# A change to a kernel

A Trainium2 kernel in raw Bass. Each change is traced through the code before it is run; then its result is given, and at the end why.

## The inputs

From the reference program:

~~~python
D_MODEL = 1024
BATCH = 1
SEQ = 512
DEPTH = 1
EPS = 1e-6
D_MIX = D_MODEL
GLA_HEADS = 4
GLA_DK = 64
GLA_DV = 128
GLA_WIDTH = GLA_HEADS * GLA_DV
GLA_QK_WIDTH = GLA_HEADS * GLA_DK
GLA_GATE_RANK = 16
GLA_GATE_NORMALIZER = 16.0
GLA_CHUNK = 64
SSD_HEADS = 8
SSD_HEAD_DIM = 64
SSD_WIDTH = SSD_HEADS * SSD_HEAD_DIM
SSD_GROUPS = 2
SSD_STATE = 64
SSD_CONV = 4
SSD_CHUNK = 128
SSD_BC_WIDTH = SSD_GROUPS * SSD_STATE
SSD_CONV_DIM = SSD_WIDTH + 2 * SSD_BC_WIDTH
IN_SIZES = (GLA_QK_WIDTH, GLA_QK_WIDTH, GLA_WIDTH, GLA_GATE_RANK, GLA_WIDTH,
            SSD_WIDTH, SSD_CONV_DIM, SSD_HEADS)
IN_TOTAL = (2 * GLA_QK_WIDTH + 2 * GLA_WIDTH + GLA_GATE_RANK
            + SSD_WIDTH + SSD_CONV_DIM + SSD_HEADS)
PEER_HEADS = 8
PEER_KEYS = 128
PEER_EXPERTS = PEER_KEYS * PEER_KEYS
PEER_TOPK = 16
PEER_DQ = 256
PEER_HALF = PEER_DQ // 2
PEER_BLOCK = 128
DEPTH_2 = 2
CHUNK = 64
N_A_LAYERS = DEPTH_2 // 2
N_B_LAYERS = DEPTH_2 - N_A_LAYERS
GMLP_BLOCK = 128
LN_EPS = 1e-5
def setup_inputs(seed=0):
    out = dict(first_inputs(seed))
    for name, value in second_inputs(seed + 1).items():
        if name != "x":
            out[name + "_2"] = value
    return out
def setup_inputs(seed=0):
    import zlib
    import numpy as np
    out = dict(_drawn_inputs(seed))
    spreads = {}
    factors = {'gla_norm_w': 3.313,
     'a_ln_b_2': 6.16,
     'ssd_conv_b': 3.333,
     'ssd_norm_w': 4.134,
     'norm_ffn_w': 3.382}
    for name, (base, spread) in spreads.items():
        noise = np.random.default_rng([zlib.crc32(name.encode()), seed]).standard_normal(out[name].shape)
        drawn = base * np.exp(spread * noise) if base else spread * noise
        out[name] = jnp.asarray(drawn.astype(out[name].dtype))
    for name, factor in factors.items():
        out[name] = (out[name] * factor).astype(out[name].dtype)
    return out
~~~

## The kernel

This version passes the check below. Parts that the changes do not touch are left out, as marked.

~~~python
import numpy as np
import concourse.bass as bass
from concourse import mybir
from contextlib import ExitStack
F32 = mybir.dt.float32
F32R = mybir.dt.float32r
I32 = mybir.dt.int32
U32 = mybir.dt.uint32
ALU = mybir.AluOpType
ACT = mybir.ActivationFunctionType
AX = mybir.AxisListType
T = 512
WR = 4
EPS = 1e-6
LN_EPS = 1e-5
NEG = -3.0e38
COLS = {}
_n = 0
for _name, _k in (("mix", 8), ("ffn", 8), ("fin", 8), ("g2", 64), ("kv", 8), ("glab", 2), ("glan", 1),
                  ("cw", 24), ("cb", 6), ("dskip", 4), ("ssdn", 4), ("dtb", 1), ("alog", 1)):
    COLS[_name] = _n
    _n += _k
NVEC = _n
class Lane:
    def __init__(self, sem):
        self.sem, self.count, self.items = sem, 0, []
    def put(self, fns, after, sem=None, by=1):
        if sem is None:
            self.count += 1
            token = (self.sem, self.count)
        else:
            token = None
        self.items.append((fns, after, sem or self.sem, by))
        return token
    def emit(self, eng):
        seen = {}
        for fns, after, sem, by in self.items:
            for s, v in after:
                if seen.get(s.name, 0) < v:
                    seen[s.name] = v
                    eng.wait_ge(s, v)
            for fn in fns[:-1]:
                fn(eng)
            last = fns[-1]
            if last is not None:
                last(eng).then_inc(sem, by)
class Ring:
    def __init__(self, bufs):
        self.bufs, self.free, self.at = bufs, [[] for _ in bufs], 0
    def take(self):
        i = self.at % len(self.bufs)
        self.at += 1
        return i, self.bufs[i], list(self.free[i])
    def release(self, i, *tokens):
        self.free[i] = list(tokens)
def build_program(nc, A, out):
    ctx = ExitStack()
    def sb(name, shape, dt=F32, scope=None):
        return (scope or ctx).enter_context(nc.sbuf_tensor(name, shape, dt))
    def sem(name):
        return ctx.enter_context(nc.semaphore(name))
    pe_l, act_l, dve_l, pool_l, sp_l = (Lane(sem(n)) for n in ("s_pe", "s_act", "s_dve", "s_pool", "s_sp"))
    def pe(fns, *after):
        return pe_l.put(fns if isinstance(fns, list) else [fns], after)
    def act(fn, *after):
        return act_l.put([fn], after)
    def dve(fn, *after):
        return dve_l.put([fn], after)
    after_part = []
    def pool(fn, *after):
        t = pool_l.put([fn], (*after, *after_part))
        after_part.clear()
        return t
    def pool_part(fn, *after):
        t = pool(fn, *after, (pool_l.sem, pool_l.count))
        after_part.append(t)
        return t
    dma_counts = {}
    def dma(dst, src, s, *after, lane=None):
        (lane or sp_l).put([lambda e: e.dma_start(dst, src)], after, sem=s, by=16)
        dma_counts[s.name] = dma_counts.get(s.name, 0) + 16
        return s, dma_counts[s.name]
    def lasts():
        return [(l.sem, l.count) for l in (pe_l, act_l, dve_l, pool_l) if l.count]
    gA = nc.dram_tensor("gA_scratch", (128, 128, T), F32, kind="Internal").ap()
    gG = nc.dram_tensor("gG_scratch", (128, 128, T), F32, kind="Internal").ap()
    hT = sb("hT", [128, 8, T])
    Xh = sb("Xh", [128, 8, T], F32R)
    Xl = sb("Xl", [128, 8, T], F32R)
    wraw = sb("wraw", [128, 4, 1024])
    wh = sb("wh", [128, WR, 1024], F32R)
    wl = sb("wl", [128, WR, 1024], F32R)
    tmpb = sb("tmpb", [128, 4, T])
    sqb = sb("sqb", [128, 2, T])
    sqacc = sb("sqacc", [128, T])
    rsb = sb("rsb", [128, 3, T])
    rst4 = sb("rst4", [128, 3, 4])
    stdb = sb("stdb", [128, T])
    ident = sb("ident", [128, 128])
    ones = sb("ones", [128, 128])
    iota = sb("iota", [128, 128])
    vec = sb("vec", [128, NVEC])
    ps = [ctx.enter_context(nc.psum_tensor(f"ps{i}", [128, T], F32)) for i in range(8)]
    def col(name, i=0, lo=0, hi=128):
        c = COLS[name] + i
        return vec[lo:hi, c:c + 1]
    tmp = Ring([tmpb[:, i, :] for i in range(4)])
    sq = Ring([sqb[:, i, :] for i in range(2)])
    banks = Ring(ps)
    s_in = sem("s_in")
    d_vec = dma(vec[:, :], A["vec"], s_in)
    c0 = pool(lambda e: e.memset(ident[:, :], 0.0))
    c_ident = pool(lambda e: e.affine_select(out=ident[:, :], in_=ident[:, :], compare_op=ALU.not_equal, fill=1.0,
                                             base=0, pattern=[[-1, 128]], channel_multiplier=1), c0)
# ... lines 115 to 127 left out
    def load_tile():
        n = state["dma"]
        if n < len(tiles):
            after = w_ready.get(n - 4, ())
            raw_ready[n] = dma(wraw[:, n % 4, :], tiles[n], wsem[n % 4], *after)
            state["dma"] += 1
    def split_tile():
        n = state["split"]
        if n >= len(tiles):
            return
        r, s = n % 4, n % WR
        free = w_used.get(n - WR, ())
        th = act(lambda e: e.activation(wh[:, s, :], wraw[:, r, :], ACT.Copy), raw_ready[n], *free)
        tl = pool(lambda e: e.tensor_tensor(wl[:, s, :], wraw[:, r, :], wh[:, s, :].bitcast(F32), ALU.subtract),
                  raw_ready[n], th, *free)
        w_ready[n] = (th, tl)
        state["split"] += 1
        load_tile()
    def next_tile():
        n = state["use"]
        state["use"] += 1
        return n, n % WR, w_ready[n]
    def tile_used(n, token):
        w_used[n] = (token,)
        split_tile()
    xt = A["xT"].rearrange("(c p) t -> p c t", p=128)
    htoks = []
    for i in range(4):
        if i == 1:
            load_tile()
            load_tile()
        htoks += [(dma(hT[:, 2 * i:2 * i + 2, :], xt[:, 2 * i:2 * i + 2, :], sem(f"s_x{i}")),)] * 2
    def three(o, ah, al, bh, bl, start, stop):
        return [lambda e: e.matmul(o, ah, bh, start=start, stop=False),
                lambda e: e.matmul(o, ah, bl, start=False, stop=False),
                lambda e: e.matmul(o, al, bh, start=False, stop=stop)]
    def linear(m_tiles, ready, evac, tiles_each=1, xh=None, xl=None, kcs=8, side=None, between=None, first=1, ring=None,
               late=None, warm=False):
        xh, xl, ring = xh or Xh, xl or Xl, ring or banks
        m, last, held = 0, None, []
        while m < m_tiles:
            group = first if m == 0 else 1
            if warm and m == m_tiles - 1:
                sqrt_next()
            bs = [ring.take() for _ in range(group)]
            for q in range(tiles_each):
                ws = [next_tile() for _ in range(group)]
                per = kcs // tiles_each
                for k in range(per):
                    kc = q * per + k
                    for (b, bank, free), (n, s, wtok) in zip(bs, ws):
                        last = pe(three(bank[:, :], wh[:, s, k * 128:(k + 1) * 128], wl[:, s, k * 128:(k + 1) * 128],
                                        xh[:, kc, :], xl[:, kc, :], kc == 0, kc == kcs - 1),
                                  *wtok, *free, *ready[kc])
                        if k == per - 1:
                            tile_used(n, last)
                    if between is not None:
                        between()
            held += [(m + i, b, bank, last) for i, (b, bank, free) in enumerate(bs)]
            m += group
            if late is not None and m < 4:
                continue
            if late is not None:
                late()
                late = None
            for i, b, bank, tok in held:
                ring.release(b, *evac(i, bank, tok))
                if side is not None:
                    side(i)
            held = []
        return last
    def linear_tok(ntiles, ready, evac, late=None):
        last = None
        for half in range(ntiles // 4):
            bs = [banks.take() for _ in range(4)]
            for q in range(4):
# ... lines 204 to 216 left out
        return last
    def split_x(c, src, tok, after, use_pool):
        th = act(lambda e: e.activation(Xh[:, c, :], src, ACT.Copy), tok, *after)
        eng = pool if use_pool else dve
        tl = eng(lambda e: e.tensor_tensor(Xl[:, c, :], src, Xh[:, c, :].bitcast(F32), ALU.subtract), th, tok, *after)
        return th, tl
    acc_free = []
    rs_used = [[], []]
    rs_count = [0]
    def sum_add(st, src, *toks):
        if not st:
            t = act(lambda e: e.activation(sqacc[:, :], src, ACT.Square), *toks, *acc_free)
            st.append(t)
            return t
        j, buf, free = sq.take()
        ts = act(lambda e: e.activation(buf, src, ACT.Square), *toks, *free)
        t = dve(lambda e: e.tensor_tensor(sqacc[:, :], sqacc[:, :], buf, ALU.add), ts, st[-1])
        sq.release(j, t)
        st.append(t)
        return ts
    def sum_done(st, scale, fixed=False, tokens=False):
        nonlocal acc_free
        i = 2 if fixed else rs_count[0] % 2
        used = [] if fixed else rs_used[i]
        rs = rsb[:, i, :]
        b, bank, free = banks.take()
# ... lines 243 to 261 left out
    RS, RS4, norm_tok = rsb[:, 2, :], rst4[:, 2, :], {}
    def stage_norm(st, tokens=False):
        def late():
            _, norm_tok["t"], _, norm_tok["t4"] = sum_done(st, 1.0 / 1024, fixed=True, tokens=tokens)
        return late
    def sqrt_next():
        act(lambda e: e.activation(warmb[:, :], epsc[:, :], ACT.Sqrt), c_eps)
    warmb = sb("warmb", [128, 1])
    epsc = sb("epsc", [128, 1])
    c_eps = pool(lambda e: e.memset(epsc[:, :], EPS))
    def fold(c, src, toks, w, i0, after):
        j, buf, free = tmp.take()
        t = dve(lambda e: e.tensor_scalar(buf, src[:, c, :], col(w, i0 + c), None, ALU.mult), d_vec, *toks, *free)
        r = split_x(c, buf, t, after, c > 0)
        tmp.release(j, *r)
        return r
    def norm_split(src, toks, w, i0, rs, tr, after):
        ready = []
        for c in range(8):
            j, buf, free = tmp.take()
            t = dve(lambda e, b=buf, c=c: e.scalar_tensor_tensor(out=b, in0=src[:, c, :], scalar=col(w, i0 + c),
                                                                 in1=rs, op0=ALU.mult, op1=ALU.mult),
                    tr, d_vec, *toks[c], *free)
            r = split_x(c, buf, t, after, c % 2 == 0)
            tmp.release(j, *r)
            ready.append(r)
        return ready
    def add_norm_fold(m, st, w, i0, htoks, after, w2=None, i2=0, tokens=False):
        rs, tr, _, _ = sum_done(st, 1.0 / 1024)
        new, ready = [], []
# ... lines 292 to 304 left out
    for _ in range(2):
        load_tile()
    ready, st = [], []
# ... lines 308 to 311 left out
    for _ in range(2):
# ... lines 313 to 335 left out
    misc_tok = []
    def scaled(dst, bank, tok, *after):
        return dve(lambda e: e.tensor_tensor(dst, bank[:, :], RS, ALU.mult), tok, norm_tok["t"], *after)
    def silu(dst, bank, tok):
        j, buf, free = tmp.take()
        t = scaled(buf, bank, tok, *free)
        t2 = act(lambda e: e.activation(dst, buf, ACT.Silu), t)
        tmp.release(j, t2)
        return t2, t
    def evac_in(m, bank, tok):
        if m == 0:
            misc_tok.append(scaled(misc[:, :], bank, tok))
            return misc_tok
        if m < 3:
            q_tok[m - 1] = scaled(qT[:, m - 1, :], bank, tok)
            return [q_tok[m - 1]]
        k_tok[m - 3] = scaled(kT[:, m - 3, :], bank, tok)
        return [k_tok[m - 3]]
# ... lines 354 to 373 left out
    linear(5, ready, evac_in, first=2, late=stage_norm(st, True))
    def evac_v(half, tc, bank, tok):
        v_tok[tc] = dve(lambda e: e.tensor_scalar(vt[:, tc, :], bank[:, :], RS4[:, tc:tc + 1], None, ALU.mult),
                        tok, norm_tok["t4"])
        return [v_tok[tc]]
# ... lines 379 to 465 left out
        def att_make(h):
            m, r = h // 2, 64 * (h % 2)
            b, bank, free = banks.take()
            t = pe([lambda e, c=c: e.matmul(bank[:, c * 128:(c + 1) * 128], kin[r:r + 64, m, c * 128:(c + 1) * 128],
                                            qT[r:r + 64, m, c * 128:(c + 1) * 128], start=True, stop=True)
                    for c in range(4)], kin_tok[m], qin_tok[m], *free)
            j, ab, af = attr.take()
            for c in range(4):
                cs = slice(c * 128, c * 128 + 128)
                t2 = dve(lambda e, cs=cs: e.copy_predicated(ab[:, cs], gmask[:, :], bank[:, cs]), t, t_gm, t_att0, *af)
            banks.release(b, t2)
            made[h] = (j, ab, t2)
# ... lines 478 to 527 left out
        cs = slice(c * 128, c * 128 + 128)
# ... lines 529 to 532 left out
    x_free = linear(14, ready, evac_rest, side=lambda m: next(steps, None))
    for _ in steps:
# ... lines 535 to 538 left out
    fence = lasts()
# ... lines 540 to 553 left out
    LT = sb("LT", [128, 4, T], scope=ssd)
# ... lines 555 to 560 left out
    b, bank, free = banks.take()
    fns = []
    for tc in range(4):
        for k, src in ((0, y), (1, acT)):
# ... lines 565 to 573 left out
        b, bank, free = banks.take()
# ... lines 575 to 585 left out
        b, bank, free = banks.take()
# ... lines 587 to 598 left out
        b, bank, free = banks.take()
# ... lines 600 to 605 left out
        b, bank, free = banks.take()
# ... lines 607 to 625 left out
        b, bank, free = banks.take()
# ... lines 627 to 669 left out
    def ssd_gate(m, t):
        obank = obs[m][1]
        t1 = dve(lambda e: e.scalar_tensor_tensor(out=xs[:, m, :], in0=xs[:, m, :], scalar=col("dskip", m),
                                                  in1=obank[:, :], op0=ALU.mult, op1=ALU.add), t)
        banks.release(obs[m][0], t1)
        yz_tok[m] = dve(lambda e: e.tensor_tensor(zs[:, m, :], zs[:, m, :], xs[:, m, :], ALU.mult), t1, z_tok[m])
    def ssd_norm(g):
        st = []
        for m in (2 * g, 2 * g + 1):
            sum_add(st, zs[:, m, :], yz_tok[m])
        rs, tr, _, _ = sum_done(st, 1.0 / 256)
        for m in (2 * g, 2 * g + 1):
            ja, ya, fa = tmp.take()
            t2 = dve(lambda e, m=m, ya=ya: e.scalar_tensor_tensor(
                out=ya, in0=zs[:, m, :], scalar=col("ssdn", m), in1=rs, op0=ALU.mult, op1=ALU.mult), tr, *fa)
            mix_ready[4 + m] = split_x(4 + m, ya, t2, [x_free], m % 2 == 0)
            tmp.release(ja, *mix_ready[4 + m])
# ... lines 687 to 697 left out
    fence = lasts()
# ... lines 699 to 702 left out
    def evac_add(m, bank, tok):
        new[m] = (dve(lambda e: e.tensor_tensor(hT[:, m, :], hT[:, m, :], bank[:, :], ALU.add), tok, *htoks[m]),)
        sum_add(st, hT[:, m, :], *new[m])
        return list(new[m])
    x_free = linear(8, [mix_ready[c] for c in range(8)], evac_add, first=2, warm=True)
    htoks = [new[m] for m in range(8)]
    rs, tr, _, _ = sum_done(st, 1.0 / 1024)
    ready = norm_split(hT, htoks, "ffn", 0, rs, tr, [x_free])
    peer = ExitStack()
    iT = sb("iT", [128, 3, T], scope=peer)
    gl = sb("gl", [128, 4, T], scope=peer)
    top = ExitStack()
    qb = sb("qb", [128, 2, T], scope=top)
    kb = sb("kb", [128, 16, 128], scope=top)
    sS = sb("sS", [128, 3, T], scope=top)
    sR = sb("sR", [128, 4, 128], scope=top)
    tv = sb("tv", [128, 4, 16, 16], scope=top)
    ti = sb("ti", [128, 4, 16, 16], U32, scope=top)
    tif = sb("tif", [128, 2, 16, 16], scope=top)
    cand = sb("cand", [128, 2, 256], scope=top)
    cand2 = sb("cand2", [128, 2, 256], scope=top)
    bs_ = sb("bs_", [128, 4, 8, 16], scope=top)
    bp = sb("bp", [128, 4, 8, 16], U32, scope=top)
    bab = sb("bab", [128, 2, 128], U32, scope=top)
    baf = sb("baf", [128, 2, 128], scope=top)
    oh16 = sb("oh16", [128, 2, 2048], scope=top)
    slot = sb("slot", [128, 2, 3, 128], scope=top)
    den = sb("den", [128, 8], scope=top)
    qbr = Ring([qb[:, i, :] for i in range(2)])
    ssr = Ring([sS[:, i, :] for i in range(3)])
    srr = Ring([sR[:, i, :] for i in range(4)])
    t_kb = dma(kb[:, :, :], A["keysT"].rearrange("m p k -> p m k"), sem("s_kb"), *fence)
    top_tok = {}
    pend = []
    def evac_q_late(m, bank, tok):
        i, qq, qf = qbr.take()
        t = act(lambda e: e.activation(qq, bank[:, :], ACT.Copy), tok, *qf, *fence)
        pend.append((m, i, qq, t))
        if len(pend) > 1:
            scores(*pend.pop(0))
        return [t]
    def scores(m, i, qq, t):
        b2, bank2, f2 = banks.take()
        t2 = pe([lambda e, tc=tc: e.matmul(bank2[:, tc * 128:(tc + 1) * 128], qq[:, tc * 128:(tc + 1) * 128], kb[:, m, :],
                                           start=True, stop=True) for tc in range(4)], t, t_kb, *f2)
        qbr.release(i, t2)
        js, ss, sf = ssr.take()
        t3 = act(lambda e: e.activation(ss, bank2[:, :], ACT.Copy), t2, *sf)
        banks.release(b2, t3)
        for tc in range(4):
            src = ss[:, tc * 128:(tc + 1) * 128]
            a8, b8 = tv[:, tc, m, 0:8], tv[:, tc, m, 8:16]
            ta = dve(lambda e, a8=a8, src=src: e.max(a8, src), t3, *fence)
# ... lines 756 to 763 left out
    linear(16, ready, evac_q_late, first=2)
    scores(*pend.pop(0))
    it_tok = {}
    tfr = {}
    def second_dve(tc):
        k2 = tc % 2
        prev = tfr.get(tc - 2, [])
        t_if = dve(lambda e: e.tensor_copy(tif[:, k2, :, :], ti[:, tc, :, :]), top_tok[15, tc], *prev)
        for h in range(8):
            c3 = cand[:, h % 2, :].rearrange("p (a b) -> p a b", b=16)
            cf, c2 = cand[:, h % 2, :], cand2[:, h % 2, :]
            a8, b8 = bs_[:, tc, h, 0:8], bs_[:, tc, h, 8:16]
            t = dve(lambda e, c3=c3, h=h: e.tensor_tensor(
                c3, tv[:, tc, 2 * h, :].unsqueeze(2).to_broadcast([128, 16, 16]),
                tv[:, tc, 2 * h + 1, :].unsqueeze(1).to_broadcast([128, 16, 16]), ALU.add), top_tok[15, tc])
            ta = dve(lambda e, a8=a8, cf=cf: e.max(a8, cf), t)
            dve(lambda e, a8=a8, cf=cf, h=h: e.max_index(bp[:, tc, h, 0:8], a8, cf), ta)
            tb = dve(lambda e, a8=a8, cf=cf, c2=c2: e.match_replace(c2, a8, cf, NEG), ta)
            tb = dve(lambda e, b8=b8, c2=c2: e.max(b8, c2), tb)
            tb = dve(lambda e, b8=b8, c2=c2, h=h: e.max_index(bp[:, tc, h, 8:16], b8, c2), tb)
        bflat = bp[:, tc, :, :].rearrange("p h k -> p (h k)")
        t1 = dve(lambda e: e.tensor_scalar(bab[:, 0, :], bflat, 4, None, ALU.logical_shift_right), tb)
        t2 = dve(lambda e: e.tensor_scalar(bab[:, 1, :], bflat, 15, None, ALU.bitwise_and), tb)
        t3 = dve(lambda e: e.tensor_copy(baf[:, :, :], bab[:, :, :]), t1, t2)
        for w in range(2):
            o4 = oh16[:, w, :].rearrange("p (h k a) -> p h k a", k=16, a=16)
            o3 = oh16[:, w, :].rearrange("p (s a) -> p s a", a=16)
            ta = dve(lambda e, o3=o3, w=w: e.tensor_tensor(
                o3, baf[:, w, :].unsqueeze(2).to_broadcast([128, 128, 16]),
                iota[:, 0:16].unsqueeze(1).to_broadcast([128, 128, 16]), ALU.is_equal), t3, c_iota)
            last = None
            tg = dve(lambda e, o4=o4, w=w: e.tensor_tensor(
                o4, o4, tif[:, k2, w:16:2, :].unsqueeze(2).to_broadcast([128, 8, 16, 16]), ALU.mult), ta, t_if)
            last = dve(lambda e, o3=o3, w=w: e.tensor_reduce(slot[:, k2, w, :], o3, AX.X, ALU.add), tg)
        b3 = bs_[:, tc, :, :]
        t = dve(lambda e: e.tensor_tensor(slot[:, k2, 2, :].rearrange("p (h k) -> p h k", k=16), b3,
                                          b3[:, :, 0:1].to_broadcast([128, 8, 16]), ALU.subtract), tb, *prev)
        tfr[tc] = [last]
        return t, last
    def second_exp(tc, t, last):
        k2 = tc % 2
        g = slot[:, k2, 2, :]
        g3 = g.rearrange("p (h k) -> p h k", k=16)
        t = act(lambda e: e.activation(g, g, ACT.Exp), t)
        t = dve(lambda e: e.tensor_reduce(den[:, :], g3, AX.X, ALU.add), t)
        t = dve(lambda e: e.reciprocal(den[:, :], den[:, :]), t)
        t = dve(lambda e: e.tensor_tensor(g3, g3, den[:, :].unsqueeze(2).to_broadcast([128, 8, 16]), ALU.mult), t)
        return t, last
    def second_transpose(tc, t, last):
        k2 = tc % 2
        b, bank, free = banks.take()
        t = pe([lambda e, w=w: e.transpose(bank[:, w * 128:(w + 1) * 128], slot[:, k2, w, :], ident[:, :])
                for w in range(3)], t, last, *free)
        t = act(lambda e: e.activation(iT[:, :, tc * 128:(tc + 1) * 128],
                                       bank[:, 0:384].rearrange("p (w t) -> p w t", w=3), ACT.Copy), t)
        banks.release(b, t)
        tfr[tc] = [t]
        it_tok[tc] = t
    gsc = {}
    def gate_setup():
        top_fence = lasts()
        top.close()
        gsc["s"] = ExitStack()
        gsc["gb"] = sb("gbuf", [128, 128, 128], scope=gsc["s"])
        oh = sb("oh", [128, 8, 2, 128], scope=gsc["s"])
        gsc["oh"] = Ring([oh[:, i, :, :] for i in range(8)])
        gsc["fence"] = top_fence
        gsc["store"] = []
        gsc["made"] = []
        gsc["sem"] = sem("s_g")
    def gate_make(tt):
        j, o, of = gsc["oh"].take()
        tc = tt // 128
        ta = dve(lambda e: e.tensor_scalar(o[:, 0, :], iota[:, :], iT[:, 0, tt:tt + 1], iT[:, 2, tt:tt + 1],
                                           ALU.is_equal, ALU.mult), it_tok[tc], *of, *gsc["fence"])
        tb = dve(lambda e: e.tensor_scalar(o[:, 1, :], iota[:, :], iT[:, 1, tt:tt + 1], None, ALU.is_equal),
                 it_tok[tc], *of)
        gsc["made"].append((tt, j, o, ta, tb))
    def gate_use():
        tt, j, o, ta, tb = gsc["made"].pop(0)
        gb, k, tl = gsc["gb"], tt % 4, tt % 128 - tt % 4
        if k == 0:
            gsc["bank"] = banks.take()
        b, bank, free = gsc["bank"]
        t = pe(lambda e: e.matmul(bank[:, k * 128:(k + 1) * 128], o[:, 0, :], o[:, 1, :], start=True, stop=True),
               ta, tb, *free)
        gsc["oh"].release(j, t)
        if k == 3:
            t = act(lambda e: e.activation(gb[:, :, tl:tl + 4].rearrange("p i t -> p t i"),
                                           bank[:, :].rearrange("p (t i) -> p t i", t=4), ACT.Copy),
                    t, *gsc["store"], *gsc["fence"])
            banks.release(b, t)
            gate_last["t"] = t
    s_ga = [sem(f"s_ga{i}") for i in range(4)]
    glr = Ring([gl[:, i, :] for i in range(4)])
    ga_store = {}
    gelu_pend = []
    def evac_u(m, bank, tok):
        i, g, gf = glr.take()
        t = act(lambda e: e.activation(g, bank[:, :], ACT.Gelu), tok, *gf, *fence)
        gelu_pend.append((m, i, g, t))
        if len(gelu_pend) > 1:
            store_u()
        return [t]
    def store_u():
        m, i, g, t = gelu_pend.pop(0)
        ga_store[m] = dma(gA[m, :, :], g, s_ga[i], t)
        glr.release(i, ga_store[m])
    plan = {}
    hold = {}
    for tc in range(4):
        plan.setdefault(6 + 7 * tc, []).append(("exp", tc))
        plan.setdefault(10 + 7 * tc, []).append(("tr", tc))
    for tc in range(4):
        for k in range(16):
            plan.setdefault(33 + 22 * tc + k, []).append(("gate", tc * 128 + k * 8))
        plan.setdefault(33 + 22 * tc + 16, []).append(("store", tc))
    for tc in range(4):
        hold[tc] = None
    gate_last = {}
    def side(m):
        for what, x in plan.get(m, ()):
            if what == "exp":
                hold[x] = second_exp(x, *second_dve(x))
            elif what == "tr":
                second_transpose(x, *hold[x])
                if x == 3:
                    gate_setup()
            elif what == "gate":
                for k in range(8):
                    gate_make(x + k)
            else:
                gv = gG.rearrange("b a t -> a b t")[:, :, x * 128:(x + 1) * 128]
                gsc["store"] = [dma(gv, gsc["gb"][:, :, :], gsc["sem"], gate_last["t"])]
        if m == 122:
            turn()
    s_la = [sem(f"s_la{i}") for i in range(4)]
    h_used, h_ready, l_free, l_ready, vst = {}, {}, {}, {}, {}
    def turn():
        vst["fence"] = lasts() + gsc["store"]
        gsc["s"].close()
        vst["scope"] = ExitStack()
        for name, n, dt in (("la", 4, F32), ("lg", 4, F32), ("Hh", 3, F32R), ("Hl", 3, F32R)):
            vst[name] = sb(name, [128, n, T], dt, scope=vst["scope"])
        for m in range(4):
            load_h(m)
        for m in range(3):
            make_h(m)
            load_h(m + 4)
    def load_h(m):
        i, la, lg = m % 4, vst["la"], vst["lg"]
        dma(la[:, i, :], gA[m, :, :], s_la[i], *l_free.get(m - 4, ()), *vst["fence"], ga_store[m])
        l_ready[m] = dma(lg[:, i, :], gG[m, :, :], s_la[i])
    def make_h(m):
        i, j = m % 4, m % 3
        la, lg, Hh, Hl = vst["la"], vst["lg"], vst["Hh"], vst["Hl"]
        t = dve(lambda e: e.tensor_tensor(la[:, i, :], la[:, i, :], lg[:, i, :], ALU.mult), l_ready[m])
        free = h_used.get(m - 3, ())
        th = act(lambda e: e.activation(Hh[:, j, :], la[:, i, :], ACT.Copy), t, *free)
        tl = dve(lambda e: e.tensor_tensor(Hl[:, j, :], la[:, i, :], Hh[:, j, :].bitcast(F32), ALU.subtract), th)
        h_ready[m] = (th, tl)
        l_free[m] = (th, tl)
    def between():
        if gsc.get("made"):
            gate_use()
    x_free = linear(128, ready, evac_u, side=side, between=between)
    while gelu_pend:
        store_u()
    acc = [banks.take() for _ in range(8)]
    Hh, Hl = vst["Hh"], vst["Hl"]
    def second(m, s, wtok, dc):
        cs = slice(dc * 128, dc * 128 + 128)
        return pe(three(acc[dc][1][:, :], wh[:, s, cs], wl[:, s, cs], Hh[:, m % 3, :], Hl[:, m % 3, :],
                        m == 0, m == 127), *wtok, *h_ready[m], *acc[dc][2])
    for m in range(125):
        n, s, wtok = next_tile()
        for dc in range(8):
            t = second(m, s, wtok, dc)
        h_used[m] = (t,)
        tile_used(n, t)
        make_h(m + 3)
        if m + 7 < 128:
            load_h(m + 7)
    sqrt_next()
    ws = [next_tile() for _ in range(3)]
    st = []
    for dc in range(8):
        for m, (n, s, wtok) in zip(range(125, 128), ws):
            t = second(m, s, wtok, dc)
            if dc == 7:
                tile_used(n, t)
        new[dc] = (dve(lambda e, dc=dc: e.tensor_tensor(hT[:, dc, :], hT[:, dc, :], acc[dc][1][:, :], ALU.add),
                       t, *htoks[dc]),)
        banks.release(acc[dc][0], *new[dc])
        sum_add(st, hT[:, dc, :], *new[dc])
    htoks = [new[m] for m in range(8)]
    fence = lasts()
    vst["scope"].close()
    peer.close()
    rs, tr, _, _ = sum_done(st, 1.0 / 1024)
    ready, st = [], []
    for c in range(8):
        t = dve(lambda e, c=c, rs=rs: e.scalar_tensor_tensor(out=hT[:, c, :], in0=hT[:, c, :], scalar=col("fin", c),
                                                             in1=rs, op0=ALU.mult, op1=ALU.mult), tr)
        new[c] = (t,)
        ready.append(fold(c, hT, new[c], "g2", 0, []))
    htoks = [new[c] for c in range(8)]
    for c in range(8):
# ... lines 972 to 984 left out
    v_toks, u_tok = {}, {}
    def evac_vn(half, tc, bank, tok):
        t = act(lambda e: e.activation(vn[:, tc, half * 512:(half + 1) * 512], bank[:, :], ACT.Gelu_apprx_tanh,
                                       scale=RS4[:, tc:tc + 1]), tok, norm_tok["t4"], *fence)
        v_toks[tc, half] = dve(lambda e: e.bn_stats(lnst[:, tc, half, :], vn[:, tc, half * 512:(half + 1) * 512]),
                               t, *fence)
        return [t]
    linear_tok(8, ready, evac_vn, late=stage_norm(st, True))
# ... lines 993 to 1005 left out
    def evac_u2(m, bank, tok):
        j, buf, free = tmp.take()
        t = dve(lambda e: e.tensor_tensor(buf, bank[:, :], RS, ALU.mult), tok, norm_tok["t"], *free)
        u_tok[m] = act(lambda e: e.activation(uT[:, m, :], buf, ACT.Gelu_apprx_tanh), t)
        tmp.release(j, u_tok[m])
        return [t]
    def gating(g):
        b, bank, free = banks.take()
        t = pe([lambda e, n=n: e.matmul(bank[:, n * 128:(n + 1) * 128], vn[:, n, g * 128:(g + 1) * 128],
                                        wsT[:, g, :], start=True, stop=True) for n in range(4)],
               *vtok.values(), t_ws, *free)
        t = dve(lambda e: e.tensor_tensor(
            mo[:, g, :].rearrange("p (n i) -> p n i", i=128), bank[:, :].rearrange("p (n i) -> p n i", i=128),
            lngb[:, 2, g * 128:(g + 1) * 128].unsqueeze(1).to_broadcast([128, 4, 128]), ALU.add), t, d_a)
        banks.release(b, t)
        gate_tok[g] = dve(lambda e: e.tensor_tensor(mo[:, g, :], mo[:, g, :], uT[:, g, :], ALU.mult), t, u_tok[g])
    def side_a(m):
        if m >= 2:
            gating(m - 2)
            if m == 7:
                gating(6)
    x_free = linear(8, ready, evac_u2, side=side_a)
    gating(7)
    ready = [split_x(g, mo[:, g, :], gate_tok[g], [x_free], g % 2 == 0) for g in range(8)]
    st = []
    def evac_mo(m, bank, tok):
        t = act(lambda e: e.activation(uT[:, m, :], bank[:, :], ACT.Copy), tok, gate_tok[m])
        return [t, sum_add(st, uT[:, m, :], t)]
    x_free = linear(8, ready, evac_mo, first=2, warm=True)
    htoks, ready, st = add_norm_fold(uT, st, "g2", 8, htoks, [x_free], "g2", 16)
    fence = lasts()
    ga.close()
    def ffn(layer, htoks, ready, st, fence, nxt, n0):
        late = stage_norm(st)
# ... lines 1040 to 1043 left out
        f_free, toks, st = [], {}, []
        for half in range(2):
            fr = {}
            def evac_up(m, bank, tok):
                j, b, free = tmp.take()
                t = act(lambda e: e.activation(b, bank[:, :], ACT.Relu), tok, *free)
                t2 = dve(lambda e: e.tensor_tensor(b, b, RS, ALU.mult), t, norm_tok["t"])
                t2 = dve(lambda e: e.tensor_tensor(b, b, b, ALU.mult), t2)
                th = dve(lambda e: e.tensor_copy(Fh[:, m, :], b), t2, *fence, *f_free)
                tl = dve(lambda e: e.tensor_tensor(Fl[:, m, :], b, Fh[:, m, :].bitcast(F32), ALU.subtract), th)
                tmp.release(j, tl)
                fr[m] = (th, tl)
                return [t]
            x_free = linear(16, ready, evac_up, first=2 - half, late=late if half == 0 else None)
            def evac_dn(m, bank, tok):
                if half == 0:
                    toks[m] = (act(lambda e: e.activation(fo[:, m, :], bank[:, :], ACT.Copy), tok, *fence),)
                else:
                    toks[m] = (dve(lambda e: e.tensor_tensor(fo[:, m, :], fo[:, m, :], bank[:, :], ALU.add),
                                   tok, *toks[m]),)
                    sum_add(st, fo[:, m, :], *toks[m])
                return list(toks[m])
            f_free = [linear(8, [fr[m] for m in range(16)], evac_dn, tiles_each=2, xh=Fh, xl=Fl, kcs=16,
                             warm=half == 1)]
        htoks, ready, st = add_norm_fold(fo, st, "g2", 32 * layer + 24, htoks, [x_free], nxt, n0)
        fence = lasts()
        sc.close()
        return htoks, ready, st, fence
    htoks, ready, st, fence = ffn(0, htoks, ready, st, fence, "kv", 0)
# ... lines 1073 to 1081 left out
    def evac_k(m, bank, tok):
        kt[m] = dve(lambda e: e.tensor_tensor(kTs[:, m, :], bank[:, :], RS, ALU.mult), tok, norm_tok["t"], *fence)
        return [kt[m]]
    linear(8, ready, evac_k, first=2, late=stage_norm(st, True))
    def evac_v2(half, tc, bank, tok):
        vtk[tc, half] = act(lambda e: e.activation(vs[:, tc, half * 512:(half + 1) * 512], bank[:, :], ACT.Copy,
                                                   scale=RS4[:, tc:tc + 1]), tok, norm_tok["t4"], *fence)
        return [vtk[tc, half]]
    x_free = linear_tok(8, ready, evac_v2)
    ready = [fold(c, hT, htoks[c], "g2", 32, [x_free]) for c in range(8)]
    def evac_q2(m, bank, tok):
        qt[m] = dve(lambda e: e.scalar_tensor_tensor(out=qTs[:, m, :], in0=bank[:, :], scalar=0.125, in1=RS,
                                                     op0=ALU.mult, op1=ALU.mult), tok, *fence)
        return [qt[m]]
    def part(*which):
        r = Ring([ps[i] for i in which])
        r.free = [banks.free[i] for i in which]
        return r
    sc_banks, tr_banks, o_banks, q_banks = part(0, 1, 2), part(3, 4), part(5), part(6, 7)
    s_b = [sem("s_b0"), sem("s_b1")]
    OFF = [0, 128, 384, 768]
    JOF = [0, 512, 896, 1152]
    bias_free = {}
    bias_tok = {}
    def load_bias(h):
        i = h % 2
        t = dma(bias[:, i, :], A["relb"][h, :, :], s_b[i], *bias_free.get(h - 2, ()), *fence)
        bias_tok[h] = pool_part(lambda e: e.memset(bias[0:64, i, 448:512], -1e30), t)
# ... lines 1110 to 1119 left out
        for I in range(4):
# ... lines 1121 to 1127 left out
        for I in range(4):
# ... lines 1129 to 1141 left out
    def att_exp(h):
        i, tn = h % 3, p_tok[h]
        for I in range(4):
            n = 128 * (I + 1)
            te = act(lambda e, n=n, I=I: e.activation(sc_[:, i, OFF[I]:OFF[I] + n], sc_[:, i, OFF[I]:OFF[I] + n],
                                                      ACT.Exp, bias=mx[:, i, 1, I:I + 1],
                                                      accum_out=mx[:, i, 2, I:I + 1]), tn)
        p_tok[h] = te
    def att_weights(h):
        i = h % 3
        tt = dve(lambda e: e.reciprocal(mx[:, i, 2, :], mx[:, i, 2, :]), p_tok[h])
        for I in range(4):
            n = 128 * (I + 1)
            p_tok[h] = dve(lambda e, n=n, I=I: e.tensor_scalar(
                sc_[:, i, OFF[I]:OFF[I] + n], sc_[:, i, OFF[I]:OFF[I] + n], mx[:, i, 2, I:I + 1], None, ALU.mult), tt)
    def att_step(h):
        i, ip, m, r = h % 3, h % 2, h // 2, 64 * (h % 2)
        free = h_free.get(h - 2, ())
        def trs(bank, o, J):
            return [lambda e, I=I: e.transpose(bank[:, o + (I - J) * 128:o + (I - J + 1) * 128],
                                               sc_[:, i, OFF[I] + J * 128:OFF[I] + (J + 1) * 128], ident[:, :])
                    for I in range(J, 4)]
# ... lines 1164 to 1193 left out
    def side_q(m):
        if m == 0:
            att_scores(0)
            att_exp(0)
            att_scores(1)
            att_exp(1)
            att_weights(0)
        else:
            att_step(2 * m - 2)
            att_step(2 * m - 1)
    x_free = linear(8, ready, evac_q2, side=side_q, ring=q_banks)
    ready = [split_x(c, qTs[:, c, :], at_tok[c], [x_free], True) for c in range(7)]
# ... lines 1206 to 1213 left out
    def evac_mo2(m, bank, tok):
        t = act(lambda e: e.activation(kTs[:, m, :], bank[:, :], ACT.Copy), tok, *after_att)
        return [t, sum_add(st, kTs[:, m, :], t)]
    x_free = linear(8, ready, evac_mo2, first=2, warm=True)
    htoks, ready, st = add_norm_fold(kTs, st, "g2", 40, htoks, [x_free], "g2", 48)
    fence = lasts()
    at.close()
    htoks, ready, st, fence = ffn(1, htoks, ready, st, fence, None, 0)
# ... lines 1222 to 1229 left out
        def body(eng, lane=lane):
            lane.emit(eng)
        reg(body)
    ctx.close()
def _tiles(w):
    k, m = w.shape
    return np.ascontiguousarray(w.reshape(k // 128, 128, m // 128, 128).transpose(2, 1, 0, 3)).reshape(
        -1, 128, k)
def _tiles_tok(w):
    k, m = w.shape
    return np.ascontiguousarray(w.reshape(4, 2, 128, m // 512, 512).transpose(3, 0, 2, 1, 4)).reshape(-1, 128, 1024)
def _up_down(up, down):
    u = _tiles(up).reshape(2, 16, 128, 1024)
    d = [_tiles(down[i * 2048:(i + 1) * 2048]).reshape(8, 128, 2, 1024).transpose(0, 2, 1, 3).reshape(16, 128, 1024)
         for i in range(2)]
    return u, d
def _layout(v):
# ... lines 1247 to 1249 left out
    at = np.cumsum([0, 256, 256, 512, 16, 512, 512, 768, 8])
    q, k, vv, gl, go, z, xbc, dt = (w[:, at[i]:at[i + 1]] for i in range(8))
    misc = np.zeros((1024, 128), np.float32)
    misc[:, 0:8] = dt
    misc[:, 32:48] = gl
    a["w_in"] = np.concatenate([_tiles(np.concatenate([misc, q, k], 1)), _tiles_tok(vv),
                                _tiles(np.concatenate([go, xbc, z], 1))], 0)
    a["w_out"] = _tiles(v["w_out"][0])
    a["w_q"] = _tiles(v["peer_w_query"][0])
    a["uT"] = np.ascontiguousarray(v["peer_u"][0].reshape(128, 128, 8, 128).transpose(1, 3, 2, 0)).reshape(
        128, 128, 1024)
    a["v"] = v["peer_v"][0]
    a["keysT"] = np.ascontiguousarray(v["peer_sub_keys"][0].reshape(16, 128, 128).transpose(0, 2, 1))
    a["w_gate2"] = v["gla_w_gate2"][0]
    wi = v["a_w_in_2"][0]
    a["a_in"] = np.concatenate([_tiles_tok(wi[:, 1024:]), _tiles(wi[:, :1024])], 0)
    a["a_out"] = _tiles(v["a_w_out_2"][0])
    for i in range(2):
        u, d = _up_down(v["w_up_2"][i], v["w_down_2"][i])
        a[f"up{i}"] = np.concatenate([u[0], d[0], u[1], d[1]], 0)
    a["w_k"] = _tiles(v["w_k_2"])
    a["w_v2"] = _tiles_tok(v["w_v_2"])
    a["w_q2"] = _tiles(v["b_w_q_2"][0])
    a["w_o2"] = _tiles(v["b_w_o_2"][0])
    a["wsT"] = np.ascontiguousarray(v["a_w_s_2"][0].transpose(2, 0, 1))
    rows = np.stack([v["a_ln_g_2"][0], v["a_ln_b_2"][0], v["a_b_s_2"][0].reshape(1024)], 0)
    a["rows"] = np.ascontiguousarray(np.broadcast_to(rows[None], (128, 3, 1024)))
    idx = np.clip(384 + np.arange(128)[:, None] - np.arange(512)[None, :], -256, 256) + 256
    a["relb"] = np.ascontiguousarray(v["b_rel_bias_2"][0][:, idx])
    def cols(x):
        return x.reshape(-1, 128).T
# ... lines 1281 to 1288 left out
def kernel(**inputs):
# ... lines 1290 to 1294 left out
    for name, a in laid.items():
        arrays[f"in_{name}"] = a
        aps[name] = nc.dram_tensor(f"in_{name}", a.shape, F32, kind="ExternalInput").ap()
    out = nc.dram_tensor("out_T", (1024, T), F32, kind="ExternalOutput").ap()
# ... lines 1299 to 1302 left out
~~~

## The check

Each version is built for the chip and then run in the instruction-level simulator with its race detector on. The run must end, and the outputs must be finite and agree with the reference within bounds. A version can fail by a data race, a semaphore race, a deadlock, NaN or inf, wrong values, a read of memory that it has not written, or a refusal by the build. The simulator fills memory that was never written with NaN and refuses most reads of bytes that still belong to an earlier tile. The race detector takes semaphore waits and drains, with what follows from them, as order. Queue order serves between TensorE's matmuls and transposes, except in the row-tile case below; on another engine it does not order a compute instruction's write after an earlier compute instruction's read, whatever the distance. It also counts as data races, when nothing orders them, two engines on one PSUM bank and 32-partition quadrant, reads included; two matmuls from different row tiles of one tiling mode into one bank and quadrant; and two Pool instructions in which different Q7 cores both read or both write the same 16 partitions, the cores being counted from each operand's start partition. A wait on an engine's compute instruction covers its earlier compute instructions. Most reads of SBUF or PSUM bytes last written under another tensor's name are refused, padding included.

## Change 1, to the kernel above

~~~diff
--- before.py
+++ after.py
@@ -11,6 +11,8 @@
 AX = mybir.AxisListType
 T = 512
 WR = 4
+SP = 64
+ND = T - SP
 EPS = 1e-6
 LN_EPS = 1e-5
 NEG = -3.0e38
@@ -82,8 +84,8 @@
         return s, dma_counts[s.name]
     def lasts():
         return [(l.sem, l.count) for l in (pe_l, act_l, dve_l, pool_l) if l.count]
-    gA = nc.dram_tensor("gA_scratch", (128, 128, T), F32, kind="Internal").ap()
-    gG = nc.dram_tensor("gG_scratch", (128, 128, T), F32, kind="Internal").ap()
+    gA = nc.dram_tensor("gA_scratch", (128, 128, ND), F32, kind="Internal").ap()
+    gG = nc.dram_tensor("gG_scratch", (128, 128, ND), F32, kind="Internal").ap()
     hT = sb("hT", [128, 8, T])
     Xh = sb("Xh", [128, 8, T], F32R)
     Xl = sb("Xl", [128, 8, T], F32R)
@@ -162,7 +164,7 @@
                 lambda e: e.matmul(o, ah, bl, start=False, stop=False),
                 lambda e: e.matmul(o, al, bh, start=False, stop=stop)]
     def linear(m_tiles, ready, evac, tiles_each=1, xh=None, xl=None, kcs=8, side=None, between=None, first=1, ring=None,
-               late=None, warm=False):
+               late=None, warm=False, t0=0):
         xh, xl, ring = xh or Xh, xl or Xl, ring or banks
         m, last, held = 0, None, []
         while m < m_tiles:
@@ -176,8 +178,9 @@
                 for k in range(per):
                     kc = q * per + k
                     for (b, bank, free), (n, s, wtok) in zip(bs, ws):
-                        last = pe(three(bank[:, :], wh[:, s, k * 128:(k + 1) * 128], wl[:, s, k * 128:(k + 1) * 128],
-                                        xh[:, kc, :], xl[:, kc, :], kc == 0, kc == kcs - 1),
+                        last = pe(three(bank[:, t0:T], wh[:, s, k * 128:(k + 1) * 128],
+                                        wl[:, s, k * 128:(k + 1) * 128], xh[:, kc, t0:T], xl[:, kc, t0:T],
+                                        kc == 0, kc == kcs - 1),
                                   *wtok, *free, *ready[kc])
                         if k == per - 1:
                             tile_used(n, last)
@@ -710,7 +713,10 @@
     ready = norm_split(hT, htoks, "ffn", 0, rs, tr, [x_free])
     peer = ExitStack()
     iT = sb("iT", [128, 3, T], scope=peer)
-    gl = sb("gl", [128, 4, T], scope=peer)
+    gl = sb("gl", [128, 4, ND], scope=peer)
+    idx = sb("idx", [128, 64], U32, scope=peer)
+    gsp = sb("gsp", [128, 64], scope=peer)
+    hid = sb("hid", [128, 64], scope=peer)
     top = ExitStack()
     qb = sb("qb", [128, 2, T], scope=top)
     kb = sb("kb", [128, 16, 128], scope=top)
@@ -728,6 +734,8 @@
     oh16 = sb("oh16", [128, 2, 2048], scope=top)
     slot = sb("slot", [128, 2, 3, 128], scope=top)
     den = sb("den", [128, 8], scope=top)
+    ef = sb("ef", [64, 128], scope=top)
+    eu = sb("eu", [64, 128], U32, scope=top)
     qbr = Ring([qb[:, i, :] for i in range(2)])
     ssr = Ring([sS[:, i, :] for i in range(3)])
     srr = Ring([sR[:, i, :] for i in range(4)])
@@ -809,6 +817,17 @@
         t = dve(lambda e: e.reciprocal(den[:, :], den[:, :]), t)
         t = dve(lambda e: e.tensor_tensor(g3, g3, den[:, :].unsqueeze(2).to_broadcast([128, 8, 16]), ALU.mult), t)
         return t, last
+    sp_tok = {}
+    def sparse_index(t, last):
+        ta = dve(lambda e: e.scalar_tensor_tensor(out=ef[:, :], in0=slot[0:64, 0, 0, :], scalar=128.0,
+                                                  in1=slot[0:64, 0, 1, :], op0=ALU.mult, op1=ALU.add), last)
+        ta = dve(lambda e: e.tensor_copy(eu[:, :], ef[:, :]), ta)
+        s_i = sem("s_idx")
+        for s in range(2):
+            rows, cs = slice(64 * s, 64 * s + 64), slice(64 * s, 64 * s + 64)
+            dma(idx[rows, :], eu[:, cs], s_i, ta, *fence)
+            sp_tok["idx"] = dma(gsp[rows, :], slot[0:64, 0, 2, cs], s_i, t, *fence)
+        tfr[0] = [sp_tok["idx"]]
     def second_transpose(tc, t, last):
         k2 = tc % 2
         b, bank, free = banks.take()
@@ -817,7 +836,7 @@
         t = act(lambda e: e.activation(iT[:, :, tc * 128:(tc + 1) * 128],
                                        bank[:, 0:384].rearrange("p (w t) -> p w t", w=3), ACT.Copy), t)
         banks.release(b, t)
-        tfr[tc] = [t]
+        tfr[tc] = [t, *(tfr[0] if tc == 0 else [])]
         it_tok[tc] = t
     gsc = {}
     def gate_setup():
@@ -860,7 +879,7 @@
     gelu_pend = []
     def evac_u(m, bank, tok):
         i, g, gf = glr.take()
-        t = act(lambda e: e.activation(g, bank[:, :], ACT.Gelu), tok, *gf, *fence)
+        t = act(lambda e: e.activation(g, bank[:, SP:T], ACT.Gelu), tok, *gf, *fence)
         gelu_pend.append((m, i, g, t))
         if len(gelu_pend) > 1:
             store_u()
@@ -875,16 +894,64 @@
         plan.setdefault(6 + 7 * tc, []).append(("exp", tc))
         plan.setdefault(10 + 7 * tc, []).append(("tr", tc))
     for tc in range(4):
-        for k in range(16):
-            plan.setdefault(33 + 22 * tc + k, []).append(("gate", tc * 128 + k * 8))
-        plan.setdefault(33 + 22 * tc + 16, []).append(("store", tc))
+        at0, toks = (33, 47, 69, 91)[tc], range(max(SP, tc * 128), tc * 128 + 128, 8)
+        for k, x in enumerate(toks):
+            plan.setdefault(at0 + k, []).append(("gate", x))
+        plan.setdefault(at0 + len(toks), []).append(("store", tc))
+    plan.setdefault(34, []).append(("rows", 0))
+    plan.setdefault(36, []).append(("rows", 1))
     for tc in range(4):
         hold[tc] = None
     gate_last = {}
+    xrow = sqb[:, :, :].rearrange("p a t -> p (a t)")
+    fetch = [tmpb[:, 2 * i:2 * i + 2, :].rearrange("p a t -> p (a t)") for i in range(2)]
+    s_f = [sem("s_f0"), sem("s_f1")]
+    row, fetched = {}, {}
+    def gather(dst, src, k, s, *after):
+        col_k = idx[:, k:k + 1]
+        pool_l.put([lambda e: e.indirect_dma_start(out=dst, out_offset=None, in_=src,
+                                                   in_offset=bass.IndirectOffsetOnAxis(ap=col_k, axis=0))],
+                   (sp_tok["idx"], *after), sem=s, by=16)
+        dma_counts[s.name] = dma_counts.get(s.name, 0) + 16
+        return s, dma_counts[s.name]
+    def row_sums():
+        row["tmp"] = [tmp.take() for _ in range(4)]
+        row["sq"] = [sq.take() for _ in range(2)]
+        free = [x for q in row["tmp"] + row["sq"] for x in q[2]]
+        x3 = fetch[0].rearrange("p (c t) -> p c t", t=128)
+        for s in range(2):
+            row["sum"] = dve(lambda e, s=s: e.tensor_tensor(
+                x3[:, :, 64 * s:64 * s + 64], Xh[:, :, 0:SP].bitcast(F32), Xl[:, :, 0:SP].bitcast(F32), ALU.add),
+                *free, *[t for r in ready for t in r])
+    def row_transposes():
+        x3 = fetch[0].rearrange("p (c t) -> p c t", t=128)
+        for half in range(2):
+            b, bank, free = banks.take()
+            t = pe([lambda e, c=c: e.transpose(bank[:, c * 128:(c + 1) * 128], x3[:, 4 * half + c, :], ident[:, :])
+                    for c in range(4)], row["sum"], *free)
+            row["x"] = act(lambda e: e.activation(xrow[:, half * 512:(half + 1) * 512], bank[:, :], ACT.Copy),
+                           t, row["sum"])
+            banks.release(b, row["x"])
+        row["t"] = t
+        for k in range(2):
+            fetched[k] = gather(fetch[k], A["un"], k, s_f[k], row["t"])
+    def row_dot(k):
+        g = fetch[k % 2]
+        row[k] = dve(lambda e: e.tensor_tensor_reduce(out=g, in0=g, in1=xrow, scale=1.0, scalar=0.0, op0=ALU.mult,
+                                                      op1=ALU.add, accum_out=hid[:, k:k + 1]), fetched[k], row["x"])
+        if k > 0 and k + 1 < 64:
+            fetched[k + 1] = gather(fetch[(k + 1) % 2], A["un"], k + 1, s_f[(k + 1) % 2], row[k - 1])
+        if k == 63:
+            for q in row["tmp"]:
+                tmp.release(q[0], row[k], row[k - 1])
+            for q in row["sq"]:
+                sq.release(q[0], row[k])
     def side(m):
         for what, x in plan.get(m, ()):
             if what == "exp":
                 hold[x] = second_exp(x, *second_dve(x))
+                if x == 0:
+                    sparse_index(*hold[x])
             elif what == "tr":
                 second_transpose(x, *hold[x])
                 if x == 3:
@@ -892,9 +959,14 @@
             elif what == "gate":
                 for k in range(8):
                     gate_make(x + k)
+            elif what == "rows":
+                (row_sums, row_transposes)[x]()
             else:
-                gv = gG.rearrange("b a t -> a b t")[:, :, x * 128:(x + 1) * 128]
-                gsc["store"] = [dma(gv, gsc["gb"][:, :, :], gsc["sem"], gate_last["t"])]
+                lo = max(SP, x * 128)
+                gv = gG.rearrange("b a t -> a b t")[:, :, lo - SP:(x + 1) * 128 - SP]
+                gsc["store"] = [dma(gv, gsc["gb"][:, :, lo - x * 128:128], gsc["sem"], gate_last["t"])]
+        if 40 <= m < 104:
+            row_dot(m - 40)
         if m == 122:
             turn()
     s_la = [sem(f"s_la{i}") for i in range(4)]
@@ -904,7 +976,10 @@
         gsc["s"].close()
         vst["scope"] = ExitStack()
         for name, n, dt in (("la", 4, F32), ("lg", 4, F32), ("Hh", 3, F32R), ("Hl", 3, F32R)):
-            vst[name] = sb(name, [128, n, T], dt, scope=vst["scope"])
+            vst[name] = sb(name, [128, n, ND], dt, scope=vst["scope"])
+        vst["vg"] = sb("vg", [128, 3, 1024], scope=vst["scope"])
+        vst["va"] = sb("va", [128, 1024], scope=vst["scope"])
+        vst["fold"] = sb("foldI", [128, 64], scope=vst["scope"])
         for m in range(4):
             load_h(m)
         for m in range(3):
@@ -926,16 +1001,41 @@
     def between():
         if gsc.get("made"):
             gate_use()
-    x_free = linear(128, ready, evac_u, side=side, between=between)
+    x_free = linear(128, ready, evac_u, side=side, between=between, t0=SP)
     while gelu_pend:
         store_u()
     acc = [banks.take() for _ in range(8)]
     Hh, Hl = vst["Hh"], vst["Hl"]
     def second(m, s, wtok, dc):
         cs = slice(dc * 128, dc * 128 + 128)
-        return pe(three(acc[dc][1][:, :], wh[:, s, cs], wl[:, s, cs], Hh[:, m % 3, :], Hl[:, m % 3, :],
+        return pe(three(acc[dc][1][:, SP:T], wh[:, s, cs], wl[:, s, cs], Hh[:, m % 3, :], Hl[:, m % 3, :],
                         m == 0, m == 127), *wtok, *h_ready[m], *acc[dc][2])
+    vg, va, foldI = vst["vg"], vst["va"], vst["fold"]
+    s_vg = [sem(f"s_vg{i}") for i in range(3)]
+    t = act(lambda e: e.activation(hid[:, :], hid[:, :], ACT.Gelu), row[63])
+    t_hid = dve(lambda e: e.tensor_tensor(hid[:, :], hid[:, :], gsp[:, :], ALU.mult), t, sp_tok["idx"])
+    t_fold = dve(lambda e: e.tensor_tensor(foldI[:, :], ident[:, 0:64], ident[:, 64:128], ALU.add),
+                 c_ident, *vst["fence"])
+    vsum, vgot = {}, {}
+    def v_get(k):
+        if k < 64:
+            vgot[k] = gather(vg[:, k % 3, :], A["v"], k, s_vg[k % 3], *vst["fence"],
+                             *([vsum[k - 3]] if k >= 3 else []))
+    def v_add(k):
+        if k == 0:
+            vsum[k] = dve(lambda e: e.tensor_scalar(va[:, :], vg[:, 0, :], hid[:, 0:1], None, ALU.mult),
+                          vgot[0], t_hid)
+        else:
+            vsum[k] = dve(lambda e: e.scalar_tensor_tensor(out=va[:, :], in0=vg[:, k % 3, :], scalar=hid[:, k:k + 1],
+                                                           in1=va[:, :], op0=ALU.mult, op1=ALU.add),
+                          vgot[k], vsum[k - 1])
+    v_get(0)
+    v_get(1)
     for m in range(125):
+        if m % 3 != 2 and 6 <= m < 6 + 96:
+            k = (m - 6) // 3 * 2 + (m - 6) % 3
+            v_get(k + 2)
+            v_add(k)
         n, s, wtok = next_tile()
         for dc in range(8):
             t = second(m, s, wtok, dc)
@@ -952,6 +1052,8 @@
             t = second(m, s, wtok, dc)
             if dc == 7:
                 tile_used(n, t)
+        t = pe(lambda e, dc=dc: e.matmul(acc[dc][1][:, 0:SP], va[:, dc * 128:(dc + 1) * 128], foldI[:, :],
+                                         start=True, stop=True), vsum[63], t_fold)
         new[dc] = (dve(lambda e, dc=dc: e.tensor_tensor(hT[:, dc, :], hT[:, dc, :], acc[dc][1][:, :], ALU.add),
                        t, *htoks[dc]),)
         banks.release(acc[dc][0], *new[dc])
@@ -1259,6 +1361,7 @@
     a["uT"] = np.ascontiguousarray(v["peer_u"][0].reshape(128, 128, 8, 128).transpose(1, 3, 2, 0)).reshape(
         128, 128, 1024)
     a["v"] = v["peer_v"][0]
+    a["un"] = v["peer_u"][0]
     a["keysT"] = np.ascontiguousarray(v["peer_sub_keys"][0].reshape(16, 128, 128).transpose(0, 2, 1))
     a["w_gate2"] = v["gla_w_gate2"][0]
     wi = v["a_w_in_2"][0]
~~~

### Trace

1. Hunks in order.
 - Constants `SP = 64`, `ND = 448`; DRAM scratch `gA`, `gG` shrink to 448 tokens.
 - `linear` gains `t0`; its matmuls use `bank[:, t0:T]`.
 - `gl` shrinks; `idx`, `gsp`, `hid` join `peer`; `ef`, `eu` join `top`.
 - `sparse_index` forms expert numbers and issues four DMAs on `s_idx`; `tfr[0]` carries that token.
 - `evac_u` reads `bank[:, SP:T]`; the plan gets new gate times and `rows` at 34 and 36.
 - `gather`, `row_sums`, `row_transposes`, `row_dot` reuse `tmpb` and `sqb`, take two banks, and use `s_f0`, `s_f1`.
 - `turn` adds `vg`, `va`, `foldI`; `v_get`/`v_add` fill `va` from `A["v"]` with `s_vg0..2`.
 - A last matmul writes `acc[dc][1][:, 0:SP]`; `_layout` adds `un`.

2. Space. The `gbuf` phase is the tallest visible one: `gl` loses 1024 bytes per partition while `idx`, `gsp`, `hid` add 768, so that phase falls by 256 bytes. The `top` phase rises by 768 bytes, with roughly 194 KiB in view. In `turn` the six arrays come to about 41 KiB against the 72 KiB of `gbuf` and `oh` that they replace. No refusal arises here.

3. `s_idx`: do the four increments confuse a wait? Loop s=0 puts 16 and 32, s=1 puts 48 and 64. The only token kept is (s_idx, 64), the full total, so an early partial count cannot satisfy it.

4. `eu` and `slot` are read by DMA, and `lasts()` does not list `s_idx`. Is the `top` memory freed too early? `second_dve(2)` at m=20 waits `*prev`, which holds `tfr[0] = [t, idx token]` after the tr entry at m=10. DVE therefore passed s_idx ≥ 64 before `top_fence` was taken at m=31, and the fence covers it. The same wait protects slot half 0 from the tc=2 rewrite.

5. `idx` rows 0..63 take slots 0..63 of tokens 0..63, and rows 64..127 take slots 64..127. The expert number is 128·i + j, at most 16383, exact in fp32. `idx` and `gsp` are DMA-written after `fence`; `hid` columns are each written by `row_dot` before the Gelu reads them. `scalar_tensor_tensor` has both inputs at partition 0, so no quadrant mismatch.

6. Gates. tc=0 makes tokens 64..127 at m=33..40, stores at 41; tc=1 at 47..62, store 63; tc=2 at 69..84, store 85; tc=3 at 91..106, store 107. `between` sits inside the k loop, eight uses per m, so eight made at m are used up at m+1 before its `side`. Groups of four start at multiples of four, and the store's slice 64:128 for tc=0 is what was written.

7. `row_sums` at m=34 takes all four `tmp` and both `sq` buffers, waits for their free lists and for all of `ready`, and writes `fetch[0]` as eight [128,128] chunks. Its lambda binds `s=s`. No other user of these rings appears inside the printed code of the 128-tile pass.

8. `row_transposes` at m=36. `Lane.put` only appends the functions; `Lane.emit` calls them at the end, in `body`. So what values do the lambdas see? The code is `for half in range(2): b, bank, free = banks.take()` and `lambda e, c=c: e.transpose(bank[:, c * 128:...], x3[:, 4 * half + c, :], ...)`. Only `c` is a default argument. `bank` and `half` are local variables of one call, looked up when the lambda runs. The copy, `lambda e: e.activation(xrow[:, half * 512:...], bank[:, :], ACT.Copy)`, is the same.

9. By emission, `half` is 1 and `bank` is the second bank taken; name them P (first) and Q (second). Emitted order:
 - PE group 1: waits row["sum"] and P's free list; transposes chunks 4..7 into Q.
 - ACT copy 1: waits PE group 1; reads Q, writes xrow[:, 512:1024].
 - PE group 2: waits row["sum"] and Q's old free list; transposes chunks 4..7 into Q again.
 - ACT copy 2: waits PE group 2; reads Q, writes xrow[:, 512:1024].
 Other helpers escape this: in `att_make`, `scores` and `gate_use` the name `bank` is assigned once per call, `three` in `linear` receives its slice as an argument, and `norm_split` binds `b=buf, c=c`.

10. Does anything order PE group 2's write of Q after ACT copy 1's read? Group 2's list is `row["sum"]` (DVE) and `*free`, the tokens recorded when Q was last released, before this call. ACT copy 1's token goes only to `banks.release(b, ...)` for P's index. Both groups are put back to back on the PE lane, with no wait between them on copy 1. Hence a PE write and an ACT read of the same bank and all four quadrants are unordered. The Trainium skill's page on PSUM says hardware does not arbitrate such a pair: it raises a collision, and readers get wrong data. The race detector has no semaphore path either.

11. Group 1 also writes Q after waiting only on P's free list, so Q's previous evacuation may be unordered too; that depends on the ring position. The race of step 10 does not depend on it.

12. A further effect: `xrow[:, 0:512]` is never written with x. It keeps squares left in `sqb` buffer 0, which are finite and written under the same name, so the dot products would be wrong. That is a value fault, seen only at the output comparison.

13. Remaining places. `gather` k+1 waits `row[k-1]`, the last reader of that fetch half. `vg` refill waits `vsum[k-3]` for three slots. `v_add` runs k=0 at m=6, k=63 at m=100. `foldI` sums partitions p and p+64. The last matmul opens its own group after the main one has stopped, in columns 0:64, before DVE reads the whole bank. Later Xh rewrites in `fold` wait on a DVE token newer than `row_sums`. Lines hidden in `sum_done` and `_layout` are not needed for these.

14. Weighing: the late-bound `bank` and `half` give an unordered TensorE write against a ScalarE read on every schedule, and wrong sums behind it. The race detector meets the first well before outputs are compared. The forecast is a data race on the PSUM bank.

Verdict before the run: it fails with a data race (chance of passing: 4 in 100).

### Result

The version failed with a data race.

~~~text
PsumBankConflict: PSUM bank conflict (core 0): Activation READ(ps5) and the earlier PE WRITE(ps5) both use PSUM bank 5, partitions 0-31, and nothing orders them: the earlier instruction is PE instruction #2326 and engine Activation is only synchronized with PE instructions through #2322.
Prior Instruction I-16007 :  PE Matmult out=[dt.float32@ps5_set+384:[[512, 128], [1, 128]]] in=[dt.float32@ident_set:[[128, 128], [1, 128]], dt.float32@tmpb_set+896:[[2048, 128], [1, 128]]] start_tensor_calc=True stop_tensor_calc=True is_transpose=True tile_size=(128, 128) tile_position=(0, 0)  update:S[s_pe]++1
Current Instruction I-5763 : ACT Activation wait:S[s_dve]>=888 out=[dt.float32@sqb_set+512:[[1024, 128], [1, 512]]] in=[dt.float32@ps5_set:[[512, 128], [1, 512]], 0, 1, 0] func=ActivationFunctionType.Copy  update:S[s_act]++1
~~~

## Trying a fix

Steps 8 to 10 found it. ps5 is Q. PE #2326 is group 2's last transpose, out +384, chunk 7 at tmpb_set+896. The Activation is copy 1, writing sqb_set+512 because half is 1, covered only through #2322, group 1's last transpose.

~~~diff
--- before.py
+++ after.py
@@ -928,8 +928,9 @@
         for half in range(2):
             b, bank, free = banks.take()
-            t = pe([lambda e, c=c: e.transpose(bank[:, c * 128:(c + 1) * 128], x3[:, 4 * half + c, :], ident[:, :])
+            t = pe([lambda e, c=c, half=half, bank=bank: e.transpose(
+                bank[:, c * 128:(c + 1) * 128], x3[:, 4 * half + c, :], ident[:, :])
                     for c in range(4)], row["sum"], *free)
-            row["x"] = act(lambda e: e.activation(xrow[:, half * 512:(half + 1) * 512], bank[:, :], ACT.Copy),
-                           t, row["sum"])
+            row["x"] = act(lambda e, half=half, bank=bank: e.activation(
+                xrow[:, half * 512:(half + 1) * 512], bank[:, :], ACT.Copy), t, row["sum"])
             banks.release(b, row["x"])
         row["t"] = t
~~~

Binding bank and half at creation gives each transpose group the bank whose free list it waits on, and each copy its own half of xrow, which also cures the wrong values of step 12. No instruction, wait or byte is added. The remaining risk is a fault the race hid: the indirect gathers, the 64 dot products or the folding matmul were never compared with the reference. Their waits and indices recount cleanly, so a pass is likely. Chance of passing: 83 in 100.

The patched version passed the check.

The pass confirms that binding `half` and `bank` cures the fault: each group of transposes now writes its own bank, and its copy reads that one. It adds no wait and gives up no part of the change. The run does not separate the binding in the transposes from the binding in the copies, so neither is proven alone, and the patched version was not run on a chip. No printed line shows another place with this slip.

## Why change 1 failed

A Python lambda looks up a variable of the enclosing function when it is called, and `emit` calls it after the loop that reassigned `bank` and `half` has ended; the rule comes from the code. A free list or a `banks.release` can be relied on to order only the buffer it was taken for; whether its tokens also cover another buffer's use depends on where that use stands on the engines. Before the change `row_transposes` did not exist.

A chip would be harmed (not run): chunks 0 to 3 are never transposed and `xrow[:, 0:512]` keeps old contents, from the code alone. The Trainium skill's page on PSUM adds that two engines using one bank and quadrant at once are not arbitrated.

The trace in hindsight. The forecast was right. Steps 8 to 10 decided it.

Step 2 is false in one count: "the six arrays" are seven, namely `la`, `lg`, `Hh`, `Hl`, `vg`, `va` and `foldI`. They total 41728 bytes, so "about 41 KiB" stands.

The result settles step 10. Step 11's earlier collision is not reported, and the failing run ended before step 12's value fault could show. The patched version has neither: group 1 writes the bank whose list it waits for, and `half=half` fills the first half of `xrow`.

To carry over. Where helpers queue lambdas for later emission, check that every name the lambda uses (bank, index) and that is assigned again before emission, by a loop or by a later line of the same function, is bound as a default argument or passed in. Otherwise the lambda acts on the last value, and its waits and releases may belong to another buffer.
